# A change to a kernel

A Trainium2 kernel in raw Bass. Each change is traced through the code before it is run; then its result is given, and at the end why.

## The inputs

From the reference program:

~~~python
D_MODEL = 1024
BATCH = 1
SEQ = 512
DEPTH = 1
DEC_BATCH = 8
DEC_SEQ = 8
PAST_LEN = 2048
PAGE_SIZE = 128
N_HEADS = 8
HEAD_DIM = 64
N_KV_HEADS = 2
Q_PER_KV = N_HEADS // N_KV_HEADS
ATTN_WIDTH = N_HEADS * HEAD_DIM
CMP_BLOCK = 64
TOP_K_BLOCKS = 16
WINDOW = 512
WIN_QBLK = 128
SLC_QBLK = 32
FORCE_SCORE = 1.0e4
POOL_WIDTH = D_MODEL - ATTN_WIDTH
POOL_WINDOWS = (2, 4, 8, 16)
N_POOL_GROUPS = len(POOL_WINDOWS)
POOL_GROUP_WIDTH = POOL_WIDTH // N_POOL_GROUPS
POOL_BUF = max(POOL_WINDOWS) - 1
KV_COLS = 2 * N_KV_HEADS * HEAD_DIM
GATE_COLS = 3 * N_HEADS
IN_COLS = ATTN_WIDTH + 3 * KV_COLS + GATE_COLS + POOL_WIDTH
N_EXPERT_GROUPS = 4
EXPERTS_PER_GROUP = 4
N_EXPERTS = N_EXPERT_GROUPS * EXPERTS_PER_GROUP
D_EXPERT = 512
TOP_K_EXPERTS = 2
EPS = 1e-6
NEG = -1e30
kernel_name = 'hymba_nsa_pool_hmoe_step'
~~~

The reference program's inputs, by name, type and shape:

~~~text
x_prompt: float32 [1, 512, 1024]
x_sample: float32 [8, 8, 1024]
cache_cmp_kv: float32 [160, 128, 2, 2, 64]
cache_slc_kv: float32 [160, 128, 2, 2, 64]
state_win_kv: float32 [8, 512, 2, 2, 64]
state_pool: float32 [8, 15, 512]
page_table: int32 [8, 16]
norm1_g: float32 [1024]
w_in: float32 [1024, 1816]
q_norm_g: float32 [64]
k_norm_cmp_g: float32 [64]
k_norm_slc_g: float32 [64]
k_norm_win_g: float32 [64]
cmp_pos_emb: float32 [64, 64]
w_cmp_k: float32 [64, 64, 64]
w_cmp_v: float32 [64, 64, 64]
pool_w: float32 [4, 128, 128]
pool_scale: float32 [512]
w_out: float32 [1024, 1024]
norm2_g: float32 [1024]
w_router_group: float32 [1024, 4]
w_router_expert: float32 [1024, 16]
w_gate: float32 [16, 1024, 512]
w_up: float32 [16, 1024, 512]
w_down: float32 [16, 512, 1024]
~~~

## The kernel

This version passes the check below. Parts that the changes do not touch are left out, as marked.

~~~python
from contextlib import ExitStack
import concourse.bass as bass
import numpy as np
from concourse import mybir
F32 = mybir.dt.float32
I32 = mybir.dt.int32
ACT = mybir.ActivationFunctionType
ALU = mybir.AluOpType
X = mybir.AxisListType.X
P = 128
D = 1024
KC = D // P
SEQ, DB, DS, PAST = 512, 8, 8, 2048
NS = DB * DS
NT = SEQ + NS
TILES = 5
ROWS = [P, P, P, P, NS]
H, HD, KVH, G = 8, 64, 2, 4
PAGES = PAST // P
NPAGES = DB * PAGES
HALF_PAGES = PAGES // 2
NBS = PAST // 64
NBP = SEQ // 64
# ... lines 24 to 28 left out
NE, NG, EPG, DE = 16, 4, 4, 512
# ... lines 30 to 32 left out
SEATS = 96
BERTH = P - SEATS
TRIO = SEATS // BERTH
NJ = NE // (TRIO + 1) * TRIO
FIRST = NE * SEATS
# ... lines 38 to 49 stand in the diff
SIDE = 67
SLOTS = 2 * SIDE
BESIDE = 2 * (SIDE - 1)
NBALL = NPAGES * 2 + NBP
# ... lines 54 to 60 left out
         ("row", P), ("tile", TILES), ("valid", TILES), ("own", H), ("quad", 1)]
def place(h):
    return h % G * KVH + h // G
def routed_at(step):
    return ROUTING.index(step) + 1
def spread(ap, axis, n):
    shape = list(ap.shape)
    shape[axis] = n
# ... lines 69 to 86 left out
def after(m, j):
    return product_order().index((m, j)) + 1
# ... lines 89 to 96 left out
def place_loads():
    idle = [(0, i, s) for i, s in enumerate((2, 3, 4, 5, 1, 0, 6, 7))]
    placed, uses = {}, [0] * 8
    for n, (e, m, done) in enumerate(matrix_loads()):
        idle.sort()
        after, _, slot = idle.pop(0)
# ... lines 103 to 125 left out
DVE_MEAN, DVE_INVERSE, DVE_KEYS, DVE_TURN, DVE_PROMPT, DVE_LOGITS, DVE_PROBS, DVE_SCORE = 1, 2, 4, 4, 5, 7, 9, 11
DVE_PC, DVE_PC_MAX, DVE_PC_SLOPE, DVE_PC_SUM, DVE_PC_SHARE, DVE_MASK, DVE_VALUES, DVE_OWN = 11, 13, 14, 16, 17, 18, 21, 24
ACT_ROOT, ACT_EXP, ACT_PC_EXP, ACT_VALUES, ACT_TURNED = 1, 8, 15, 25, 26
def psum_plan():
    plan, used, nxt = {}, [0] * 8, [0]
    def add(name, bank=None, pool=8):
        if bank is None:
            bank = nxt[0] % pool
# ... lines 134 to 217 left out
        for half in range(2):
# ... lines 219 to 239 left out
def hybrid_step(nc, a, out, scratch):
    with ExitStack() as ctx:
        def sb(name, shape, dt=F32):
            return ctx.enter_context(nc.sbuf_tensor(name, shape, dt))
        def sem(name):
            return ctx.enter_context(nc.semaphore(name))
        def sems(name, n):
            return [sem(f"{name}{i}") for i in range(n)]
        bank = [ctx.enter_context(nc.psum_tensor(f"bank{i}", [P, 512], F32)) for i in range(8)]
        EXPERT_BANKS = (bank[0], bank[1]), (bank[2], bank[3]), (bank[7], bank[3]), bank[4], (bank[5], bank[6])
# ... lines 250 to 267 left out
        def view(t, o, *shape):
            n = int(np.prod(shape))
            v = t[:, o:o + n]
            if len(shape) == 2:
                v = v.rearrange("p (a b) -> p a b", b=shape[1])
            if len(shape) == 3:
                v = v.rearrange("p (a b c) -> p a b c", b=shape[1], c=shape[2])
            return v
        arena = sb("arena", [P, 6 * 4096])
        proj = sb("proj", [P, TILES, COLS])
        xh = sb("xh", [P, TILES, D])
# ... lines 279 to 284 left out
        kTw = sb("kTw", [P, NT])
        KCT = sb("KCT", [P, NBALL])
        VC = sb("VC", [P, 2, P])
# ... lines 288 to 296 left out
        st = sb("st", [P, 96])
        posc = sb("posc", [P, 2])
        kpb = sb("kpb", [P, KVH * NBP])
        ident, ones, upper, gsum, eones = (mats[:, i, :] for i in range(5))
        table, at = {}, 0
# ... lines 302 to 309 left out
        pflat = proj[:, :, :].rearrange("p a b -> p (a b)")
# ... lines 311 to 334 left out
        def chunk_free(eng, r, d):
# ... lines 336 to 340 left out
            else:
                eng.wait_ge(chunk_used, n + 1)
# ... lines 343 to 381 left out
        n2 = [view(qflat, i * D, D) for i in range(2)]
# ... lines 383 to 392 left out
        pair16 = view(kTw, 96, 2, TILES * NE).rearrange("p k (i e) -> p k i e", e=NE)
        pos, ex = (view(kTw, 256 + i * 10, 2, TILES) for i in range(2))
# ... lines 395 to 402 stand in the diff
        r1 = [view(kTw, 480 + i * 5, TILES) for i in range(10)]
        gates1 = sb("gates1", [P, 2, TILES])
        gates2 = sb("gates2", [P, 2, TILES])
        inside = sb("inside", [P, 2, TILES])
        row_i = sb("row_i", [P, 2, 2, TILES], I32)
        slot_i = sb("slot_i", [P, 2, TILES], I32)
        tokid = sb("tokid", [P, TILES], I32)
        idx = sb("idx", [P, NE], I32)
        idx_of_quads = sb("idx_of_quads", [P, QUADS, NJ], I32)
        chosen = view(kTw, 0, TILES + 1, NE)
        blocks = lambda t, n: [t[:, i * P:(i + 1) * P] for i in range(n)]
        picks = blocks(shares[:, :, :].rearrange("p a b -> p (a b)"), 4) + blocks(second[:, :, :].rearrange("p a b -> p (a b)"), 4) \
            + blocks(qTs[:, :, :].rearrange("p a b -> p (a b)"), 2)
# ... lines 416 to 421 stand in the diff
        wslot.append(view(amT[:, :, :].rearrange("p a b -> p (a b)"), 0, 4096))
        wslot.append(view(queries_bias, 0, 4096))
        placed = place_loads()
        xg = [view(pflat, i * D, D) for i in range(2)]
        def chunk_of(row, k):
            return row.rearrange("p (q k) -> p k q", k=KC)[:, k, :]
        def normed(i):
            return n2[i % 2] if i < TILES - 1 else xg[0]
        xgT = [view(pflat, (2 + i) * D, KC, P) for i in range(TRIO)]
        sg = [view(pflat, 5 * D + i * DE, DE) for i in range(TRIO)]
        heT = [view(pflat, 5 * D + (TRIO + i) * DE, DE // P, P) for i in range(2)]
        ytok = [view(pflat, 5 * D + (TRIO + 2) * DE, D), view(queries, 0, D)]
        over_yb = [expert_area(3 * 4096 + k * D, D) for k in range(2)]
        over_idx = sb("over_idx", [P, 1], I32)
        passed = sb("passed", [1, 1], I32)
# ... lines 437 to 443 stand in the diff
        ld_half = sem("first_quarter_of_w_in_loaded")
        ld_c0 = sem("identity_loaded")
# ... lines 446 to 459 left out
        st_out = sem("outputs_stored")
        st_res = sem("results_stored")
# ... lines 462 to 508 left out
        ld_w = sems("expert_matrix_loaded", 8)
        product = sem("expert_product_done")
        down_half = sem("half_of_down_done")
# ... lines 512 to 525 stand in the diff
        o_w = sem("more_matrices_loaded")
        o_x = sem("more_transposed")
        o_xc = sem("more_copied")
# ... lines 529 to 536 left out
        o_yl = sem("more_rows_gathered")
# ... lines 538 to 540 left out
        scattered = sem("tokens_scattered")
        quads_ready = sem("lanes_of_quads_ready")
        blocks_turned = sem("blocks_of_gathered_turned")
# ... lines 544 to 551 stand in the diff
            return k if half == 0 else HALF_PAGES + (k + 1) % HALF_PAGES
        def second_page(half, k):
# ... lines 554 to 560 left out
        def key_buffer_free(eng, t, j):
            n = 10 * t + j - 8
            if n >= 0:
                t0, j0 = n // 10, n % 10
                for name in [("win_s", t0)] if j0 >= 8 else [("slc_s", t0, j0 // 4, half) for half in range(2)]:
                    filled(eng, name)
# ... lines 567 to 572 stand in the diff
            def load_x(i, signal):
                src = a["x_prompt"][0, i * P:(i + 1) * P, :] if i < 4 else a["x_sample"].rearrange("b q d -> (b q) d")
                sp.dma_start(xh[0:ROWS[i], i, :], src).then_inc(signal, 16)
                if i == 4 and signal is ld_x[4]:
                    sp.dma_start(xh[NS:P, i, :], src).then_inc(signal, 16)
            load_x(0, ld_x[0])
            sp.dma_start(ident, a["c_mats"][:, 0, :]).then_inc(ld_c0, 16)
# ... lines 580 to 640 left out
            def store(dst, src, signal=st_out):
                sp.dma_start(dst, src).then_inc(signal, 16)
# ... lines 643 to 692 left out
            for t in range(2, PAIRS):
                filled(sp, ("slc_k", t - 2, 1, 1, 1))
                load_slc(2 * t, 0, 1)
                if t == 2:
# ... lines 697 to 699 left out
                    sp.wait_ge(st_out, 16 * N_OUT)
# ... lines 701 to 720 left out
            def load_matrix(e, m, after):
                slot = placed[e, m][0]
                if m < 2:
                    dst = wslot[slot].rearrange("p (k f) -> p k f", k=KC)
                    src = (a["w_gate"], a["w_up"])[m][e].rearrange("(p k) f -> p k f", p=P)
                else:
                    dst = wslot[slot].rearrange("p (k f) -> p k f", k=DE // P)
                    src = a["w_down"][e].rearrange("(k p) f -> p k f", p=P)
                if after:
                    sp.wait_ge(product, after)
                sp.dma_start(dst, src).then_inc(ld_w[slot], 16)
# ... lines 732 to 739 left out
            with sp.If(crowded(sp)):
                sp.wait_ge(product, after(2, NJ - 1))
                sp.wait_ge(early_added, 1)
                with sp.Fori(0, NE) as e:
                    sp.wait_ge(o_p, e * MORE)
                    for j in range(3):
                        if j < 2:
                            dst = wslot[j].rearrange("p (k f) -> p k f", k=KC)
                            src = (a["w_gate"], a["w_up"])[j][bass.ds(e, 1), :, :].rearrange("a (p k) f -> p (a k) f", p=P)
                        else:
# ... lines 750 to 761 stand in the diff
            def xT(i):
                n = ROWS[i]
# ... lines 764 to 796 left out
            def compress(r, d):
# ... lines 798 to 805 left out
                for par in range(2):
                    rows = slice(64 * par, 64 * par + 64)
# ... lines 808 to 862 left out
            def beside(u):
# ... lines 864 to 867 left out
                if u == PE_LOGITS:
# ... lines 869 to 871 left out
                    for t in range(PAIRS):
                        for s in range(2):
                            b = 2 * t + s
                            for h in range(KVH):
                                rows, q = slice(64 * h, 64 * h + 64), rows_of(s, h)
# ... lines 877 to 923 left out
            def p_scores(u):
# ... lines 925 to 927 left out
                for k in range(KVH):
                    rows = slice(64 * k, 64 * k + 64)
# ... lines 930 to 977 left out
            def scores_of(t, name, keys_at, n):
                opened(pe, name)
                for s in range(2):
                    for h in range(KVH):
                        rows, q = slice(64 * h, 64 * h + 64), rows_of(s, h)
# ... lines 983 to 1185 left out
                last = pe.matmul(ps("idx")[:, 0:NJ], picks[n], tok_at[:, k, i, :], start=n == 0, stop=n == 2 * TILES - 1)
            written(last, "idx")
            more = crowded(pe)
# ... lines 1189 to 1197 left out
            BG, BU, BX, BH, BY = EXPERT_BANKS
# ... lines 1199 to 1211 left out
            def both(j, m, dst, rows, c, start, stop):
                own, shared = (wslot[placed[e, m][0]][:, c] for e in experts_of(j))
                for q in range(TRIO + 1):
                    part = slice(BERTH * q, BERTH * (q + 1))
                    ins = pe.matmul(dst[part, :], rows[:, part], own if q < TRIO else shared, start=start, stop=stop)
                return ins
            def gate_product(j, between):
                pe.wait_ge(xgt_ready, 2 * j + 1 if j < BY_PE else BY_PE + j + 1)
                loaded(j, 0)
                if j >= 2:
                    pe.wait_ge(sg_ready, j - 1)
# ... lines 1223 to 1228 left out
                ins.then_inc(product, 1)
            def up_product(j, between):
# ... lines 1231 to 1233 left out
                for k in range(KC):
                    if k == KC // 2:
                        between()
                    ins = both(j, 1, BU[j % 2][:, :], xgT[j % TRIO][:, k, :], slice(k * DE, (k + 1) * DE), k == 0, k == KC - 1)
                ins.then_inc(product, 1)
            def hidden_T(j):
                pe.wait_ge(he_ready, j + 1)
# ... lines 1241 to 1247 stand in the diff
            def down_product(j, between):
                loaded(j, 2)
                pe.wait_ge(ht_taken, j + 1)
                for half in range(2):
# ... lines 1252 to 1255 left out
                    for k in range(DE // P):
                        c = k * D + half * 512
                        ins = both(j, 2, BY[half][:, :], heT[j % 2][:, k, :], slice(c, c + 512), k == 0, k == DE // P - 1)
# ... lines 1259 to 1265 stand in the diff
            for n, (m, j) in enumerate(order):
# ... lines 1267 to 1272 stand in the diff
                    hidden_T(NJ - 1)
                (gate_product, up_product, down_product)[m](j, between)
            with pe.If(more):
                pe.wait_ge(y_taken, 2 * NJ)
                with pe.Fori(0, NE) as e:
                    with pe.Fori(0, MORE) as t:
# ... lines 1279 to 1291 left out
                        for k in range(DE // P):
                            ins = pe.transpose(BH[:, k * P:(k + 1) * P], sg[0][:, k * P:(k + 1) * P], ident)
                        ins.then_inc(o_ht, 1)
                        pe.wait_ge(o_hc, n + 1)
                        for half in range(2):
                            for k in range(DE // P):
                                c = k * D + half * 512
# ... lines 1299 to 1313 stand in the diff
                filled(sc, name)
                return sc.activation(dst, ps(name)[:, :].rearrange("p (k t) -> p k t", k=4)[:, :, 0:n], ACT.Copy)
            sc.dma_start(g1[:, :], a["norm1_g"].rearrange("(k p) -> p k", p=P), allow_slow_non_contiguous=True).then_inc(ld_g1, 16)
            sc.wait_ge(cleared, 2)
            for i in range(TILES):
# ... lines 1319 to 1321 left out
                sc.activation(view(pflat, 0, D), xh[:, i, :], ACT.Square, accum_out=st[:, i:i + 1]).then_inc(act_sq, 1)
            sc.wait_ge(ms_ready, 1)
            sc.activation(st[:, 16:21], st[:, 8:13], ACT.Sqrt).then_inc(rt_ready, 1)
            sc.wait_ge(ms_ready, 2)
            for c in range(4):
                for i in range(TILES):
                    n = ROWS[i]
                    if (c * TILES + i) % 2 == 0:
                        filled(sc, ("in", c, i))
                        for q in range(2 if i == 4 else 0):
                            r = slice(NS * q, NS * q + NS)
                            last = sc.activation(proj[0:NS, 4, c * WC + q * WH:c * WC + (q + 1) * WH], ps(("in", c, 4))[r, 0:WH], ACT.Copy,
                                                 scale=rstd[r, 0, 4:5])
                        if i < 4:
                            last = sc.activation(proj[0:n, i, c * WC:(c + 1) * WC], ps(("in", c, i))[0:n, 0:WC], ACT.Copy,
                                                 scale=rstd[0:n, 0, i:i + 1])
                        read(last, ("in", c, i))
                if c == 2:
# ... lines 1340 to 1347 left out
                    sc.activation(gate[:, :, :], proj[:, :, CGATE:CGATE + 24], ACT.Exp, scale=-1.0).then_inc(g_exp, 1)
# ... lines 1349 to 1355 left out
            for i in range(TILES):
                n = ROWS[i]
                dst = qT[:, :, i * P:(i + 1) * P] if i < 4 else qTs[:, :, :]
                read(copy4(("qT", i), dst, n), ("qT", i))
            pairs = prompt_pairs()
            def p_exp(u):
# ... lines 1362 to 1364 left out
                for k in range(KVH):
# ... lines 1366 to 1368 left out
                    sc.activation(z, z, ACT.Exp, bias=st[:, m:m + 1], scale=-1.0, accum_out=st[:, d:d + 1]).then_inc(p_e, 1)
            for u in range(AHEAD):
                p_exp(u)
            for u in range(NP + 3):
# ... lines 1373 to 1383 left out
                if w is not None:
# ... lines 1385 to 1388 left out
                    sc.activation(shares[:, :, :], spread(d.rearrange("p (h a) -> p h a", a=1), 2, HD), ACT.Copy).then_inc(p_g, 1)
                w = fourth_at(u, 5)
                if w is not None:
# ... lines 1392 to 1396 left out
                    dst = amT[:, 0:4, i * P:(i + 1) * P] if b == 0 else second[:, :, :]
# ... lines 1398 to 1414 left out
                for r, d in compress_steps(u + 1):
                    if r == 1 and d % 4 == 3:
                        sc.wait_ge(regrouped, regrouped_at(0, HD - 1) + 1)
                        chunk_free(sc, r, d)
                        sc.activation(chunk_out(r, d), chunk_in(d), ACT.Copy).then_inc(by_scalar, 1)
            def exponentials(t):
                d = 72 + 2 * (t % 2)
                sc.wait_ge(s_z, t + 1)
                sc.activation(S[t % 2], S[t % 2], ACT.Exp, bias=st[:, 80:81], scale=-1.0, accum_out=st[:, d:d + 1]).then_inc(s_e, 1)
                sc.wait_ge(w_z, t + 1)
                sc.activation(SN[t % 2], SN[t % 2], ACT.Exp, bias=st[:, 81:82], scale=-1.0, accum_out=st[:, d + 1:d + 2]).then_inc(w_e, 1)
# ... lines 1426 to 1461 left out
            for i in range(TILES):
                n = ROWS[i]
                if i == 4:
# ... lines 1465 to 1467 left out
                    sc.sem_inc(h_moved, 1)
# ... lines 1469 to 1471 left out
                sc.activation(proj[0:n, 0:2, CU:CU + 512], xh[0:n, i, :].rearrange("p (k c) -> p k c", k=2), ACT.Square,
                              accum_out=st[0:n, 8 + i:9 + i]).then_inc(h_sq, 1)
                sc.wait_ge(h_ms, i + 1)
                sc.activation(st[0:n, 16 + i:17 + i], st[0:n, 24 + i:25 + i], ACT.Sqrt).then_inc(h_rt, 1)
# ... lines 1476 to 1481 left out
                sc.dma_start(scratch["n2"][i * P:i * P + n, :], normed(i)[0:n, :]).then_inc(n_stored[i % 2], 16)
            sc.wait_ge(routed, routed_at("exponents"))
# ... lines 1484 to 1486 left out
            def gate_taken(j):
                if j >= TRIO:
                    sc.wait_ge(ht_full, j - TRIO + 1)
                sc.wait_ge(product, after(0, j))
                sc.activation(sg[j % TRIO], BG[j % 2][:, :], ACT.Silu).then_inc(sg_ready, 1)
            def down_taken(j):
                if j >= 2:
                    sc.wait_ge(st_y[j % 2], j // 2 * 32)
                for half in range(2):
                    sc.wait_ge((down_half, product)[half], (j + 1, after(2, j))[half])
                    sc.activation(ytok[j % 2][:, half * 512:(half + 1) * 512], BY[half][:, :], ACT.Copy).then_inc(y_taken, 1)
                    if j + 1 < NJ:
                        c = slice(half * 512, (half + 1) * 512)
                        sc.wait_ge(y_taken, j * 2 + half + 1)
                        sc.dma_start(scratch["y"].rearrange("(r j) d -> r j d", j=NJ - 1)[0:P, j, c], ytok[j % 2][:, c])\
# ... lines 1502 to 1507 stand in the diff
                    down_taken(j)
            with sc.If(more):
                with sc.Fori(0, NE) as e:
                    with sc.Fori(0, MORE) as t:
# ... lines 1512 to 1520 left out
                        for half in range(2):
                            sc.activation(more_rows[:, half * 512:(half + 1) * 512], BY[half][:, :], ACT.Copy).then_inc(o_y, 1)
                        sc.wait_ge(o_y, n * 2 + 2)
                        dst = scratch["more_y"].rearrange("(r e) d -> r e d", e=NE)[bass.ds(t * P, P), bass.ds(e, 1), :]
                        sc.dma_start(dst, more_rows.rearrange("p (a d) -> p a d", a=1)).then_inc(o_st, 16)
        @block.vector
        def _(ve):
            steps = [0]
            def link(ins):
                steps[0] += 1
                ins.then_inc(dve, 1)
                ve.wait_ge(dve, steps[0])
# ... lines 1533 to 1545 left out
            ve.tensor_scalar(st[:, 8:13], st[:, 0:5], 1.0 / D, EPS, ALU.mult, ALU.add).then_inc(ms_ready, 1)
            ve.wait_ge(rt_ready, 1)
            ve.reciprocal(rstd[:, 0, :], st[:, 16:21]).then_inc(ms_ready, 1)
# ... lines 1549 to 1594 left out
            def raw(r):
                for par in range(2):
# ... lines 1597 to 1599 left out
                    for g in range(2):
                        rows = slice(64 * g, 64 * g + 64)
# ... lines 1602 to 1612 left out
            ve.wait_ge(dve, steps[0])
# ... lines 1614 to 1618 left out
            def turned(src, dst, prompt_at, signal, halves=range(2)):
                s4 = src.rearrange("p (g n h) -> p g n h", g=2, h=2)
                pages_at = dst[:, 0:DB * NBS].rearrange("p (g n r) -> p g n r", g=2, r=2)
                for h in halves:
                    for par in range(2):
                        at, of = slice(64 * h, 64 * h + 64), slice(64 * par, 64 * par + 64)
                        ve.tensor_copy(pages_at[at, :, :, par], s4[of, :, 0:NPAGES // 2, h]).then_inc(signal, 1)
                        blocks = s4[of, :, NPAGES // 2:SIDE - 1, h].rearrange("p (a g) n -> p a g n", a=1)
                        to = prompt_at.rearrange("p (a g n r) -> p a g n r", g=2, n=2, r=2)[at, :, :, :, par]
                        ve.tensor_copy(to, spread(blocks, 1, to.shape[1])).then_inc(signal, 1)
            def queries_of_sample(part):
                taken(ve, ("qT", 4))
                for h, half in share([(h, half) for h in range(KVH) for half in range(2)], AHEAD, part):
                    dst = queries[64 * half:64 * half + 64, 0:PAIRS * P].rearrange("p (b k g q) -> p k g b q", k=KVH, g=G, q=DS)[:, h]
# ... lines 1633 to 1637 left out
            def beside(u):
# ... lines 1639 to 1643 left out
                if DVE_INVERSE <= u < DVE_INVERSE + 2:
                    ve.wait_ge(kc_rt, 1)
                    part = slice((u - DVE_INVERSE) * BESIDE, (u - DVE_INVERSE + 1) * BESIDE)
# ... lines 1647 to 1709 left out
                if u == DVE_OWN:
                    filled(ve, "vcT")
                    rows = slice(0, H * NBP)
# ... lines 1713 to 1912 left out
            for i in range(TILES):
# ... lines 1914 to 1920 left out
                def inverse_root():
                    ve.wait_ge(h_sq, i + 1)
                    ve.tensor_scalar(st[0:n, 24 + i:25 + i], st[0:n, 8 + i:9 + i], 1.0 / D, EPS, ALU.mult, ALU.add).then_inc(h_ms, 1)
                    ve.wait_ge(h_rt, i + 1)
                    ve.reciprocal(rstd[0:n, 1, i:i + 1], st[0:n, 16 + i:17 + i]).then_inc(n_ready, 1)
# ... lines 1926 to 1981 left out
            for i in range(TILES):
                for k in range(2):
                    ve.tensor_scalar(picks[2 * i + k], table["row"], row[:, k, i:i + 1], None, ALU.is_equal).then_inc(picks_ready, 1)
# ... lines 1985 to 1987 left out
            ve.sem_inc(routed, 1)
            filled(ve, "idx")
            ve.tensor_copy(idx[:, 0:NJ], ps("idx")[:, 0:NJ]).then_inc(routed, 1)
            ve.tensor_copy(last_token, ps("idx")[:, NJ - 1:NJ])
            read(ve.tensor_copy(seats, ps("idx")[:, 0:NJ]), "idx")
# ... lines 1993 to 1996 left out
            ve.tensor_tensor(r1[6], top[:, 1, :], top[:, 0, :], ALU.subtract).then_inc(routed, 1)
# ... lines 1998 to 2001 left out
            ve.sem_inc(routed, 1)
# ... lines 2003 to 2011 left out
            ve.sem_inc(routed, 1)
            BG, BU, BX, BH, BY = EXPERT_BANKS
# ... lines 2014 to 2018 left out
            def turned_rows(j):
                ve.wait_ge(xg_ld[j % 2], 16 + (j // 2) * QUADS * 16)
                if j >= TRIO:
                    ve.wait_ge(product, after(1, j - TRIO))
                x = xgT[j % TRIO]
                for q in range(QUADS):
                    ve.transpose(x[:, :, q * LANES:(q + 1) * LANES], xg[j % 2][:, q * QD:(q + 1) * QD].rearrange("p (i k) -> p k i", k=KC))\
                        .then_inc(blocks_turned, 1)
# ... lines 2027 to 2033 stand in the diff
                ve.wait_ge(ht_full, j + 1)
# ... lines 2035 to 2052 stand in the diff
            link(ve.scalar_tensor_tensor(slot_f, pos, float(NE), which, ALU.mult, ALU.add))
            link(ve.tensor_copy(slot_i[:, :, :], slot_f))
# ... lines 2055 to 2072 stand in the diff
            for n, (m, j) in enumerate(order):
                if n + 1 < len(order) and order[n + 1][0] == 2:
                    if m == 1 and order[n + 1][1] == j:
                        gathered_rows(0)
                        hidden(j)
                        hidden_taken(j)
                        continue
# ... lines 2080 to 2091 stand in the diff
                        ve.wait_ge(o_x, n + 1)
                        ve.tensor_tensor(xgT[0][:, 4:8, :], BX[1][:, :].rearrange("p (k t) -> p k t", k=4), bc(g2_rows[:, 4:8], P), ALU.mult)\
                            .then_inc(o_xc, 1)
# ... lines 2095 to 2098 left out
                        ve.tensor_copy(heT[0], BH[:, :].rearrange("p (k t) -> p k t", k=4)).then_inc(o_hc, 1)
                for i in range(TILES):
                    m = ROWS[i]
                    ve.wait_ge(o_yl, 32 * (i + 1))
                    for k in range(2):
# ... lines 2104 to 2114 stand in the diff
            def alone(ins, signal):
                n = counts[id(signal)] = counts.get(id(signal), 0) + 1
                ins.then_inc(signal, 1)
                po.wait_ge(signal, n)
            alone(po.memset(st[:, :], 0.0), cleared)
# ... lines 2120 to 2141 left out
            def store_windows(b):
                po.wait_ge(ld_win_state[b % 4], 16 * (b // 4 + 1))
                dst = out["new_win_kv_sample"][b].rearrange("q c h d -> q (c h d)")
                po.dma_start(dst[0:120, :], wst[b % 4][8:P, 0, :]).then_inc(st_win[b % 4], 16)
                po.dma_start(dst[120:504, :].rearrange("(n p) c -> p n c", p=P), wst[b % 4][:, 1:4, :]).then_inc(st_win[b % 4], 16)
# ... lines 2147 to 2208 left out
            po.wait_ge(routed, routed_at("indices"))
            po.wait_ge(n_stored[0], 48)
            po.wait_ge(n_stored[1], 32)
            for j in range(BY_PE):
                po.indirect_dma_start(xg[j % 2], None, scratch["n2"], bass.IndirectOffsetOnAxis(idx[:, j:j + 1], 0))\
# ... lines 2214 to 2219 stand in the diff
                    po.wait_ge(blocks_turned, QUADS * (j - 2 * BY_PE + 1))
# ... lines 2221 to 2227 stand in the diff
            po.wait_ge(blocks_turned, QUADS * (NJ - BY_PE))
            for i in range(TILES):
                n = ROWS[i]
# ... lines 2231 to 2237 stand in the diff
                    n = ROWS[i]
                    for k in range(2):
                        po.indirect_dma_start(scratch["tokens"], bass.IndirectOffsetOnAxis(slot_i[0:n, k, i:i + 1], 0),
                                              tokid[0:n, i:i + 1], None).then_inc(scattered, 16)
                po.wait_ge(scattered, 16 * 2 * TILES)
                with po.Fori(0, NE) as e:
                    with po.Fori(0, MORE) as t:
# ... lines 2245 to 2251 left out
                        po.wait_ge(early_added, 1)
# ... lines 2253 to 2256 left out
                for i in range(TILES):
                    m = ROWS[i]
                    if i:
                        po.wait_ge(o_add, 2 * i)
# ... lines 2261 to 2266 stand in the diff
            po.wait_ge(st_pool, 16 * (1 + DB))
N_C1 = 16 * (1 + 3 + 2 + 4 + 2 + 1 + 2)
N_OUT = 3 + 3 + DB
def tables():
# ... lines 2271 to 2320 left out
    for g, w in enumerate(WINDOWS):
# ... lines 2322 to 2329 left out
        row = np.arange(120)
# ... lines 2331 to 2353 left out
def kernel(**inputs):
# ... lines 2355 to 2358 left out
    for name, value in [(n, inputs[n]) for n in _INS] + list(tables().items()):
        value = np.ascontiguousarray(value)
        arrays[f"in_{name}"] = value
        ins[name] = nc.dram_tensor(f"in_{name}", value.shape, mybir.dt.from_np(value.dtype), kind="ExternalInput").ap()
    for name, shape in _OUTS:
        outs[name] = nc.dram_tensor(f"out_{name}", shape, F32, kind="ExternalOutput").ap()
# ... lines 2365 to 2370 stand in the diff
    return tuple(r.results[0][f"out_{name}"] for name, _ in _OUTS)
~~~

## The check

Each version is built for the chip and then run in the instruction-level simulator with its race detector on. The run must end, and the outputs must be finite and agree with the reference within bounds. A version can fail by a data race, a semaphore race, a deadlock, NaN or inf, wrong values, a read of memory that it has not written, or a refusal by the build. The simulator fills memory that was never written with NaN and refuses most reads of bytes that still belong to an earlier tile. The race detector takes semaphore waits and drains, with what follows from them, as order. Queue order serves between TensorE's matmuls and transposes, except in the row-tile case below; on another engine it does not order a compute instruction's write after an earlier compute instruction's read, whatever the distance. It also counts as data races, when nothing orders them, two engines on one PSUM bank and 32-partition quadrant, reads included; two matmuls from different row tiles of one tiling mode into one bank and quadrant; and two Pool instructions in which different Q7 cores both read or both write the same 16 partitions, the cores being counted from each operand's start partition. A wait on an engine's compute instruction covers its earlier compute instructions. Most reads of SBUF or PSUM bytes last written under another tensor's name are refused, padding included.

## Change 1, to the kernel above

~~~diff
--- before.py
+++ after.py
@@ -38,12 +38,13 @@
 EARLY = (NJ - 1) * P
 QUADS, LANES = 4, P // 4
 QD = D // QUADS
-ROUTING = ("counts", "indices", "exponents", "quads", "last_shares", "places")
+ROUTING = ("counts", "indices", "exponents", "quads", "last_shares", "places", "seat_indices")
 BY_PE = 2
 EPS = 1e-6
 NEG = -1e30
-WARM = (1, 1, 3, 3, 3)
-FINAL = (0, 1, 2, 3, 4, 7, 5)
+WARM = (1, 1, 3, 3, 2)
+FINAL = (0, 1, 2, 3)
+UNUSED = 1024
 AHEAD = 3
 TINY = 1.1754943508222875e-38
 PAIRS = 4
@@ -395,8 +396,11 @@
         slot_f = view(kTw, 276, 2, TILES)
         last_hot = view(kTw, 300, 2, TILES)
         is_last = view(kTw, 310, 2, TILES)
-        last_token, last_share = view(kTw, 320, 1), view(kTw, 321, 1)
-        last_at = view(kTw, 322, TILES)
+        last_columns = view(kTw, 300, 2, 2 * TILES)
+        last_token, last_share, last_used = view(kTw, 320, 1), view(kTw, 321, 1), view(kTw, 322, 1)
+        last_at, last_shift = view(kTw, 323, 1), view(kTw, 324, 1)
+        not_last = view(kTw, 544, 2, TILES)
+        by_token = view(kTw, 554, TILES, 4)
         over_f = view(kTw, 286, 2, TILES)
         in_fourth, base, late, job, row, beyond, which = (view(kTw, 330 + i * 10, 2, TILES) for i in range(7))
         r4 = [view(kTw, 400 + i * 20, TILES, NG) for i in range(4)]
@@ -416,6 +420,8 @@
         lanes_of, seats = view(queries, 512, QUADS, P), view(kTw, 532, NJ)
         tok_at = view(pflat, 8960, 2, TILES * NJ).rearrange("p k (i e) -> p k i e", e=NJ)
         nmax = sb("nmax", [1, 1], I32)
+        seat_table = sb("seat_table", [P, 4])
+        seat_idx = sb("seat_idx", [P, 2], I32)
         def expert_area(o, *shape):
             return view(arena, (SLC + o) % (6 * 4096), *shape)
         wslot = [expert_area(i * 4096, 4096) for i in range(6)]
@@ -437,7 +443,8 @@
         at_last = [placed[e, m][0] for e in experts_of(NJ - 1) for m in range(3)]
         spare = [wslot[s] for s in range(8) if s not in at_last]
         yb = [[view(spare[i // 2], (i % 2 * 2 + k) * D, D) for k in range(2)] for i in range(4)] + [xg]
-        spot = blocks(pflat[:, 8704:8960], 2) + blocks(KCT[:, 0:2 * P], 2) + blocks(VC[:, 0, :], 1)
+        same_token, token_diagonal, spot_of_sample = pflat[:, 8704:8704 + P], pflat[:, 8704 + P:8960], VC[:, 0, 0:NS]
+        seat_rows, other_rows = (view(pflat, (2 + i) * D, D) for i in range(2))
         more_rows = expert_area(5 * 4096, D)
         ld_x = sems("x_loaded", TILES)
         ld_win = sems("w_in_loaded", 2)
@@ -512,14 +519,14 @@
         xg_ld = sems("tokens_gathered", 2)
         xt_full = sem("gathered_transposed")
         xgt_ready = sem("gathered_copied")
-        sg_ready = sem("silu_ready")
+        sg_ready = sem("silu_and_scaled_seat_rows_ready")
         he_ready = sem("hidden_ready")
         ht_full = sem("hidden_transposed")
         ht_taken = sem("hidden_copied")
         y_taken = sem("expert_rows_copied")
         st_y = sems("expert_rows_stored", 2)
         y_ld = sems("expert_rows_gathered", TILES)
-        y_ready = sem("result_halves_ready")
+        y_ready = sem("result_rows_ready")
         o_idx = sem("more_idx_loaded")
         o_passed = sem("more_idx_passed")
         o_xg = sem("more_tokens_gathered")
@@ -544,8 +551,9 @@
         picks_ready = sem("slot_onehots_ready")
         early_added = sem("gathered_rows_added")
         last_full = sem("last_shares_and_products_full")
+        ld_seat = sem("seat_tables_and_rows_moved")
         routed = sem("routing_step_done")
-        last_ready = sem("last_spread_ready")
+        last_ready = sem("last_seat_matrices_ready")
         def rows_of(s, h):
             return slice(64 * s + 32 * h, 64 * s + 32 * h + 32)
         def first_page(half, k):
@@ -567,6 +575,8 @@
         def crowded(eng):
             eng.wait_ge(routed, routed_at("counts"))
             return eng.value_load(nmax[:, :], min_val=0, max_val=NT) > SEATS
+        def uncrowded(eng):
+            return eng.value_load(nmax[:, :], min_val=0, max_val=NT) < SEATS + 1
         block = ctx.enter_context(nc.Block())
         @block.sync
         def _(sp):
@@ -750,12 +760,13 @@
                             dst = wslot[j].rearrange("p (k f) -> p k f", k=DE // P)
                             src = a["w_down"][bass.ds(e, 1), :, :].rearrange("a (k p) f -> p (a k) f", p=P)
                         sp.dma_start(dst, src).then_inc(o_w, 16)
-            for n in range(2 * TILES):
-                i, c = n % TILES, slice(n // TILES * 512, (n // TILES + 1) * 512)
-                sp.wait_ge(y_ready, n + 1)
-                dst = out["y_prompt"][0, i * P:(i + 1) * P, c] if i < 4 else out["y_sample"].rearrange("b q d -> (b q) d")[:, c]
-                sp.dma_start(dst, xh[0:ROWS[i], i, c]).then_inc(st_res, 16)
-            sp.wait_ge(st_res, 32 * TILES)
+            for i in range(TILES - 1):
+                sp.wait_ge(y_ready, i + 1)
+                sp.dma_start(out["y_prompt"][0, i * P:(i + 1) * P, :], xh[:, i, :]).then_inc(st_res, 16)
+            sp.wait_ge(y_ready, TILES + 3)
+            sp.dma_start(out["y_sample"].rearrange("b q d -> (b q) d"), xh[0:NS, TILES - 1, :]).then_inc(st_out, 16)
+            sp.wait_ge(st_res, 16 * (TILES - 1))
+            sp.wait_ge(st_out, 16 * (N_OUT + 1))
         @block.tensor
         def _(pe):
             pe.wait_ge(ld_c0, 16)
@@ -1241,7 +1252,7 @@
                 if j:
                     pe.wait_ge(ht_taken, j)
                 else:
-                    pe.wait_ge(last_ready, 1)
+                    pe.wait_ge(last_ready, 3)
                 for k in range(DE // P):
                     ins = pe.transpose(BH[:, k * P:(k + 1) * P], sg[j % TRIO][:, k * P:(k + 1) * P], ident)
                 ins.then_inc(ht_full, 1)
@@ -1259,7 +1270,8 @@
                     ins.then_inc((down_half, product)[half], 1)
             pe.wait_ge(routed, routed_at("last_shares"))
             for n in range(2 * TILES):
-                last = pe.matmul(BH[:, 0:1], picks[n], last_hot[:, n % 2, n // 2:n // 2 + 1], start=n == 0, stop=n == 2 * TILES - 1)
+                c = n % 2 * TILES + n // 2
+                last = pe.matmul(BH[:, 0:2], picks[n], last_columns[:, :, c], start=n == 0, stop=n == 2 * TILES - 1)
             last.then_inc(last_full, 1)
             gathered_T(0)
             order = product_order()
@@ -1267,6 +1279,9 @@
                 def between():
                     if (m, j) == (0, 0):
                         gathered_T(1)
+                    if n == 2:
+                        pe.wait_ge(last_ready, 2)
+                        pe.matmul(BH[:, P:2 * P], ones, token_diagonal, start=True, stop=True).then_inc(last_full, 1)
                     if n + 1 < len(order) and order[n + 1][0] == 2 and order[n + 1][1] < NJ - 1:
                         hidden_T(order[n + 1][1])
                 if (m, j) == (2, NJ - 1):
@@ -1299,15 +1314,11 @@
                                 ins = pe.matmul(BY[half][:, :], heT[0][:, k, :], wslot[2][:, c:c + 512], start=k == 0, stop=k == DE // P - 1)
                         ins.then_inc(o_p, 1)
                 pe.wait_ge(o_y, 2 * NE * MORE)
-            pe.wait_ge(last_ready, TILES)
-            for n in range(2 * TILES):
-                i, half = n % TILES, n // TILES
-                if i == 0:
+            for n, (stationary, rows) in enumerate(((same_token, P), (spot_of_sample, NS))):
+                for half in range(2):
                     pe.wait_ge(y_taken, 2 * NJ - 1 + half)
-                if n >= 7:
-                    pe.wait_ge(y_ready, n - 6)
-                pe.matmul(bank[FINAL[n % 7]][0:ROWS[i], :], spot[i][:, 0:ROWS[i]], ytok[(NJ - 1) % 2][:, half * 512:(half + 1) * 512],
-                          start=True, stop=True).then_inc(last_full, 1)
+                    pe.matmul(bank[FINAL[2 * n + half]][0:rows, :], stationary, ytok[(NJ - 1) % 2][:, half * 512:(half + 1) * 512],
+                              start=True, stop=True).then_inc(last_full, 1)
         @block.scalar
         def _(sc):
             def copy4(name, dst, n):
@@ -1502,6 +1513,9 @@
                             .then_inc(st_y[j % 2], 16)
             more = crowded(sc)
             for m, j in product_order():
+                if (m, j) == (0, NJ - 1):
+                    sc.wait_ge(ld_seat, 48)
+                    sc.activation(seat_rows, seat_rows, ACT.Copy, scale=seat_table[:, 2:3]).then_inc(sg_ready, 1)
                 if m == 0:
                     gate_taken(j)
                 if m == 2:
@@ -2027,7 +2041,7 @@
                 ve.wait_ge(blocks_turned, QUADS * (j - BY_PE + 1))
                 ve.tensor_tensor(x, x, bc(g2_rows[:, :], P), ALU.mult).then_inc(xgt_ready, 1)
             def hidden(j):
-                ve.wait_ge(sg_ready, j + 1)
+                ve.wait_ge(sg_ready, j + 1 + (j == NJ - 1))
                 ve.wait_ge(product, after(1, j))
                 ve.tensor_tensor(sg[j % TRIO], sg[j % TRIO], BU[j % 2][:, :], ALU.mult).then_inc(he_ready, 1)
             def hidden_taken(j):
@@ -2035,18 +2049,33 @@
                 if j >= 2:
                     ve.wait_ge(product, after(2, j - 2))
                 ve.tensor_copy(heT[j % 2], BH[:, :].rearrange("p (k t) -> p k t", k=DE // P)).then_inc(ht_taken, 1)
-            def last_spread():
+            def last_seats():
                 ve.wait_ge(last_full, 1)
-                link(ve.tensor_copy(last_share, BH[:, 0:1]))
-                for i in range(TILES):
-                    ve.tensor_scalar(spot[i], table["row"], last_at[:, i:i + 1], last_share, ALU.is_equal, ALU.mult)\
-                        .then_inc(last_ready, 1)
+                ve.tensor_copy(last_share, BH[:, 0:1])
+                link(ve.tensor_copy(last_used, BH[:, 1:2]))
+                link(ve.scalar_tensor_tensor(last_shift, last_token, -float(UNUSED), last_used, ALU.add, ALU.mult))
+                link(ve.tensor_scalar(seat_idx[:, 0:1], last_shift, float(UNUSED), None, ALU.add))
+                ve.tensor_scalar(spot_of_sample, table["row"][:, 0:NS], last_at, last_share, ALU.is_equal, ALU.mult).then_inc(last_ready, 1)
+                ve.tensor_scalar(token_diagonal, ident, last_token, None, ALU.mult).then_inc(last_ready, 1)
+            def seats_of_same_token():
+                ve.wait_ge(last_full, 2)
+                ve.tensor_scalar(same_token, BH[:, P:2 * P], last_token, last_share, ALU.is_equal, ALU.mult).then_inc(last_ready, 1)
+            def seat_indices():
+                ve.wait_ge(ld_seat, 32)
+                ve.tensor_copy(seat_idx[:, 1:2], seat_table[:, 0:1]).then_inc(routed, 1)
             def gathered_rows(i):
                 n = ROWS[i]
                 ve.wait_ge(y_ld[i], 32)
                 for k in range(2):
                     link(ve.scalar_tensor_tensor(xh[0:n, i, :], yb[i][k][0:n, :], gates1[0:n, k, i:i + 1], xh[0:n, i, :],
                                                  ALU.mult, ALU.add))
+            def other_row_added():
+                ve.wait_ge(ld_seat, 64)
+                link(ve.scalar_tensor_tensor(seat_rows, other_rows, seat_table[:, 1:2], seat_rows, ALU.mult, ALU.add))
+            def last_half_added(x, n, half):
+                part = x[:, half * 512:(half + 1) * 512]
+                ve.wait_ge(last_full, 3 + 2 * n + half)
+                ve.tensor_tensor(part, bank[FINAL[2 * n + half]][0:part.shape[0], :], part, ALU.add).then_inc(y_ready, 1)
             gathered(0)
             link(ve.tensor_tensor(pair16, hot, over_k(wide("expert", NE)), ALU.mult))
             link(ve.tensor_reduce(which, pair16, X, ALU.add))
@@ -2055,18 +2084,26 @@
             link(ve.scalar_tensor_tensor(over_f, row, NJ - 1.0, job, ALU.mult, ALU.add))
             link(ve.tensor_tensor(over_f, over_f, is_last, ALU.subtract))
             link(ve.tensor_scalar(row_i[:, 0], over_f, EARLY - 1.0, None, ALU.min))
+            link(ve.tensor_scalar(not_last, is_last, -1.0, 1.0, ALU.mult, ALU.add))
+            other = by_token[:, :, 0]
+            link(ve.tensor_tensor(other, over_f[:, 0], over_f[:, 1], ALU.subtract))
+            link(ve.tensor_tensor(other, other, not_last[:, 0], ALU.mult))
+            link(ve.tensor_tensor(other, other, over_f[:, 1], ALU.add))
+            link(ve.tensor_scalar(other, other, EARLY - 1.0, None, ALU.min))
+            ve.tensor_copy(by_token[:, :, 2], st[:, 16:16 + TILES])
+            ve.memset(by_token[:, :, 3], 0.0)
             link(ve.tensor_scalar(over_f, slot_f, -float(FIRST), None, ALU.add))
             link(ve.tensor_scalar(row_i[:, 1], over_f, 0.0, None, ALU.max))
             link(ve.tensor_scalar(inside[:, :, :], over_f, 0.0, None, ALU.is_lt))
-            ve.sem_inc(routed, 1)
             link(ve.tensor_tensor(gates1[:, :, :], gates2[:, :, :], inside[:, :, :], ALU.mult))
             link(ve.tensor_tensor(gates2[:, :, :], gates2[:, :, :], gates1[:, :, :], ALU.subtract))
-            link(ve.tensor_scalar(is_last, is_last, -1.0, 1.0, ALU.mult, ALU.add))
-            link(ve.tensor_tensor(gates1[:, :, :], gates1[:, :, :], is_last, ALU.mult))
-            link(ve.tensor_scalar(last_at, table["tile"], -1.0, last_token, ALU.mult, ALU.add))
-            last_spread()
+            link(ve.tensor_tensor(gates1[:, :, :], gates1[:, :, :], not_last, ALU.mult))
+            link(ve.tensor_tensor(by_token[:, :, 1], gates1[:, 0, :], gates1[:, 1, :], ALU.add))
+            ve.sem_inc(routed, 1)
+            link(ve.tensor_scalar(last_at, table["tile"][:, TILES - 1:TILES], -1.0, last_token, ALU.mult, ALU.add))
+            last_seats()
             gathered(1)
-            more = crowded(ve)
+            more, calm = crowded(ve), uncrowded(ve)
             ve.wait_ge(xgt_ready, 2 * BY_PE)
             turned_rows(BY_PE)
             order = product_order()
@@ -2080,12 +2117,25 @@
                     hidden_taken(order[n + 1][1])
                 if m == 1:
                     hidden(j)
+                if n == 2:
+                    seats_of_same_token()
                 if m == 2 and j + TRIO < NJ:
                     turned_rows(j + TRIO)
-            for i in range(1, TILES):
-                gathered_rows(i)
-            ve.sem_inc(early_added, 1)
+                if (m, j) == (2, NJ - 2 * TRIO):
+                    seat_indices()
+            forked = steps[0]
+            with ve.If(calm):
+                ve.sem_inc(y_ready, 1)
+                for i in range(1, TILES - 1):
+                    gathered_rows(i)
+                    ve.sem_inc(y_ready, 1)
+                other_row_added()
+            joined, steps[0] = steps[0], forked
             with ve.If(more):
+                for i in range(1, TILES):
+                    gathered_rows(i)
+                ve.sem_inc(dve, joined + 2 - steps[0])
+                ve.sem_inc(early_added, 1)
                 with ve.Fori(0, NE) as e:
                     with ve.Fori(0, MORE) as t:
                         n = e * MORE + t
@@ -2104,11 +2154,15 @@
                         ve.scalar_tensor_tensor(xh[0:m, i, :], over_yb[k][0:m, :], gates2[0:m, k, i:i + 1], xh[0:m, i, :],
                                                 ALU.mult, ALU.add).then_inc(o_add, 1)
                         ve.wait_ge(o_add, 2 * i + k + 1)
-            for n in range(2 * TILES):
-                i, half = n % TILES, n // TILES
-                x = xh[0:ROWS[i], i, half * 512:(half + 1) * 512]
-                ve.wait_ge(last_full, n + 2)
-                ve.tensor_tensor(x, bank[FINAL[n % 7]][0:ROWS[i], :], x, ALU.add).then_inc(y_ready, 1)
+                ve.sem_inc(y_ready, TILES - 1)
+                ve.wait_ge(o_yl, 32 * TILES + 16)
+            steps[0] = joined
+            for half in range(2):
+                last_half_added(seat_rows, 0, half)
+            with ve.If(calm):
+                gathered_rows(TILES - 1)
+            for half in range(2):
+                last_half_added(xh[0:NS, TILES - 1, :], 1, half)
         @block.gpsimd
         def _(po):
             counts = {}
@@ -2214,6 +2268,13 @@
                     .then_inc(xg_ld[j % 2], 16)
             po.wait_ge(routed, routed_at("quads"))
             for j in range(BY_PE, NJ):
+                if j == NJ // 2:
+                    po.wait_ge(routed, routed_at("places"))
+                    po.dma_start(scratch["by_token"].rearrange("(i p) c -> p i c", p=P), by_token).then_inc(ld_seat, 16)
+                if j == NJ // 2 + 1:
+                    po.wait_ge(ld_seat, 16)
+                    po.indirect_dma_start(seat_table[:, :], None, scratch["by_token"], bass.IndirectOffsetOnAxis(idx[:, NJ - 1:NJ], 0))\
+                        .then_inc(ld_seat, 16)
                 if j < 2 * BY_PE:
                     po.wait_ge(xt_full, 2 * (j - BY_PE) + 2)
                 else:
@@ -2221,7 +2282,11 @@
                 for q in range(QUADS):
                     po.indirect_dma_start(xg[j % 2][:, q * QD:(q + 1) * QD], None, scratch["n2"].rearrange("n (a c) -> (n a) c", a=QUADS),
                                           bass.IndirectOffsetOnAxis(idx_of_quads[:, q, j:j + 1], 0)).then_inc(xg_ld[j % 2], 16)
-            po.wait_ge(routed, routed_at("places"))
+            po.wait_ge(product, after(1, NJ - 2))
+            po.wait_ge(ld_seat, 32)
+            po.indirect_dma_start(seat_rows, None, scratch["n2"], bass.IndirectOffsetOnAxis(idx[:, NJ - 1:NJ], 0)).then_inc(ld_seat, 16)
+            po.wait_ge(routed, routed_at("seat_indices"))
+            po.wait_ge(ld_seat, 48)
             po.wait_ge(st_y[0], 32 * (NJ // 2))
             po.wait_ge(st_y[1], 32 * (NJ // 2 - 1))
             po.wait_ge(product, after(2, NJ - 2))
@@ -2231,7 +2296,10 @@
                 for k in range(2):
                     po.indirect_dma_start(yb[i][k][0:n, :], None, scratch["y"], bass.IndirectOffsetOnAxis(row_i[0:n, 0, k, i:i + 1], 0))\
                         .then_inc(y_ld[i], 16)
-            with po.If(crowded(po)):
+                if i == TILES - 2:
+                    po.indirect_dma_start(other_rows, None, scratch["y"], bass.IndirectOffsetOnAxis(seat_idx[:, 1:2], 0)).then_inc(ld_seat, 16)
+            more = crowded(po)
+            with po.If(more):
                 po.wait_ge(ld_zero, 16 * 5)
                 po.wait_ge(ld_c1, N_C1)
                 for i in range(TILES):
@@ -2261,6 +2329,16 @@
                     for k in range(2):
                         po.indirect_dma_start(over_yb[k][0:m, :], None, scratch["more_y"],
                                               bass.IndirectOffsetOnAxis(row_i[0:m, 1, k, i:i + 1], 0)).then_inc(o_yl, 16)
+            po.wait_ge(st_res, 16 * (TILES - 1))
+            y_rows = out["y_prompt"].rearrange("b s d -> (b s) d")
+            with po.If(more):
+                po.wait_ge(ld_seat, 64)
+                po.indirect_dma_start(seat_rows, None, y_rows, bass.IndirectOffsetOnAxis(seat_idx[:, 0:1], 0),
+                                      bounds_check=SEQ - 1, oob_is_err=False).then_inc(o_yl, 16)
+            po.wait_ge(y_ready, TILES + 1)
+            po.indirect_dma_start(y_rows, bass.IndirectOffsetOnAxis(seat_idx[:, 0:1], 0), seat_rows, None,
+                                  bounds_check=SEQ - 1, oob_is_err=False).then_inc(ld_seat, 16)
+            po.wait_ge(ld_seat, 80)
             for s in st_win:
                 po.wait_ge(s, 64)
             po.wait_ge(st_out, 16 * N_OUT)
@@ -2365,6 +2443,7 @@
     scratch = {"n2": nc.dram_tensor("normed_rows", (NT, D), F32).ap(),
                "tokens": nc.dram_tensor("token_of_slot", (NE * CAP, 1), I32).ap(),
                "y": nc.dram_tensor("expert_rows", (EARLY, D), F32).ap(),
+               "by_token": nc.dram_tensor("seat_table_by_token", (TILES * P, 4), F32).ap(),
                "more_y": nc.dram_tensor("more_expert_rows", (NE * MORE * P, D), F32).ap()}
     hybrid_step(nc, ins, outs, scratch)
     r = run_bass_kernel_spmd(nc, [arrays], core_ids=[0])
~~~

### Trace

1. The diff, in order.
- Constants: `ROUTING` gains `"seat_indices"`; `WARM`'s last entry goes 3 to 2; `FINAL` becomes banks 0 to 3; `UNUSED = 1024`.
- kTw views: `last_columns` 300-319, scalars 320-324, `not_last` 544-553, `by_token` 554-573.
- New SBUF: `seat_table` and `seat_idx`. `same_token` and `token_diagonal` lie in pflat 8704-8959, `spot_of_sample` in VC, and `seat_rows`/`other_rows` over xgT[0]/xgT[1].
- Semaphores: new `ld_seat`; `sg_ready`, `y_ready`, `last_ready` and `last_full` get new counts.
- sp: four whole-tile stores, then the sample store on `st_out`.
- PE: a two-column share matmul, a `ones` matmul at n == 2, four final matmuls.
- Scalar: scales `seat_rows` at (0, NJ-1).
- Vector: seat matrices, table columns, `If(calm)`/`If(more)` with `steps` forked.
- Pool: table store, seat gathers, final scatter into y_prompt. A DRAM scratch of (640, 4) is added.

2. Constants. TRIO = 96/32 = 3, NJ = 12, EARLY = 1408. Does a kTw view collide? r1 ends at 530, `seats` holds 532-543, `not_last` 544-553, `by_token` 554-573, and kTw has 576 columns. Scalars 320-324 stop below `in_fourth` at 330. No overlap.

3. Share matmul. `c = n % 2 * TILES + n // 2` selects last_hot[k, i] at column c and is_last[k, i] ten columns on. The old code overwrote `is_last`; the new one writes `not_last`, so the PE read of `is_last` meets no late write on printed lines. BH[:, 0:2] yields share and used. `(last_token - 1024) * used + 1024` gives the token or 1024, and both the unused value and sample tokens (512 up) exceed bound 511. Arithmetic holds.

4. Same-token matrix. `token_diagonal` is diag(token); `ones` as stationary puts token[n] on every partition. `same_token[p, n]` is share[p] where tokens agree. A token seated twice in the last job gets the full sum in both seats, so the two scatter writes carry identical rows. The DMA rule in the Trainium skill (DMA: Bandwidth & Descriptors) on repeated scatter indices says one writer's data is kept; both are the same. Whether the detector objects to this within one DMA is not stated.

5. BH order. The share matmul gives last_full 1; Vector copies columns 0 and 1 and links the second copy, whose wait covers the first. `last_ready` 1 is `spot_of_sample`, 2 is `token_diagonal`. PE at n == 2 waits 2 and writes BH[:, 128:256], giving last_full 2; Vector reads it for last_ready 3, and `hidden_T(0)` waits 3. No PE write overlaps a Vector read in bank 4.

6. Can that chain deadlock? Vector runs `hidden_taken(order[n + 1][1])` before the `if n == 2` call. If order[3] were (2, 0), Vector would wait ht_full 1 while PE's `hidden_T(0)` waited for last_ready 3, a cycle. If the order opens (0,0), (1,0), (0,1), (1,1), (2,0), the transpose falls at n == 3 and nothing cycles. The body of `product_order` is left out. The printed special case for (1, 11) followed by (2, 11) fixes the tail, not the head. This stays open and counts as the main risk.

7. Silu counts. Gates 0 to 10 give 11, the seat scaling 12, gate 11 gives 13; `hidden(11)` waits 11 + 1 + 1 = 13. `gate_product` waits at most sg_ready 10, so the extra increment disturbs no wait.

8. Seat buffers. On the uncrowded path xgT[0] last serves job 9 and xgT[1] job 10. Pool waits `after(1, NJ - 2)`, past both ups, before gathering. Scalar waits ld_seat 48. `other_rows` is issued after Pool's wait for 48 and after both st_y waits, 192 and 160, so scratch y is complete for jobs 0 to 10.

9. ld_seat as one counter: 16 table, 32 seat_table, 48 seat_rows, 64 other_rows, 80 scatter. Could a later DMA fill an earlier wait? Each is issued after Pool has waited for the previous total, and the scatter after y_ready 6, which follows Vector's wait for 64 when calm; when crowded Pool waits for 64 itself. Closed.

10. Table contents. All four columns of `by_token` are written; the unlinked copy and memset precede linked instructions whose waits cover them, then `sem_inc(routed)`. "places" is 6 and "seat_indices" 7. Seat indices at (2, 6) need ld_seat 32, issued in Pool's trip j = 7; trip 6 needs blocks_turned 12, reached by `turned_rows(4)` at (2, 1). No cycle. Column 0 chooses the k that is not last; column 1 is the masked gate sum; column 2 is the root that turns n2 back into h.

11. Fork of `steps`. Calm: 3 x 2 + 1 = 7 links, joined = f + 7, then two more for tile 4, f + 9. More: 8 links and `sem_inc(dve, f + 9 - (f + 8))` = 1, also f + 9. Equal.

12. `y_ready`: calm 1 + 3 = 4, crowded 4; seat halves make 6, sample halves 8. sp waits 1 to 4 and then 8, Pool 6. `st_res` 64 precedes both the crowded read of y_rows and the scatter, so DRAM stores are ordered. Crowded `o_yl` 176: the extra gather comes after st_res, hence after all 160.

13. `st_out` now gains one. Pool waits 16 * N_OUT; could the sample store fill it? sp itself has `sp.wait_ge(st_out, 16 * N_OUT)` inside the earlier pair loop, before that store, so the first 14 are complete.

14. Final PSUM: banks 0 to 3 last served gates and ups 10 and 11; PE's earlier he_ready and ht_taken waits, with sg_ready behind them, order those reads. last_full 3 to 6 match `3 + 2 * n + half`. Per-bank use is single, so no bank is refilled.

15. `early_added` is now raised only under `more`; its printed waits on sp and Pool are also there. Removing the unconditional raise strands nobody.

16. Weighing: values, counts and buffer lifetimes agree. The riskiest new access is PE's write of BH at n == 2, closed against hidden transposes by `pe.wait_ge(last_ready, 3)`. The remaining doubt is the unseen head of the product order, which would make a deadlock if (2, 0) came fourth. No printed line proves it, so a pass is forecast with that reservation.

Verdict before the run: it passes the check (chance of passing: 64 in 100).

### Result

The version passed the check.

## Why change 1 passed

A near version deadlocked:

~~~text
DeadlockException: Deadlock detected!
simulate(): machine quiescent with 6 timeline(s) still parked — deadlock:
  Core 0: DVE waits for an instruction of its own.
  The program has branches, so an instruction said to be still to come may never run.
  Core 0: DVE is stuck at I-8619 (TensorScalarPtr, kernel.py:2070): dve_step (Sem155) is 139 and must be >= 147. DVE I-8619 (TensorScalarPtr, kernel.py:2070) would add 1, but DVE is stuck at it.
  Core 0: ACT is stuck at I-11050 (EventSemaphore): barrier_Pool_Activation_PE_DVE_SP_release (Sem97) is 0 and must be >= 1. PL I-11059 (EventSemaphore) would add 4, but comes 1 instruction after I-11058, where PL is stuck.
[cut]
~~~

From that version to this one:

~~~diff
--- before.py
+++ after.py
@@ -2124,4 +2124,5 @@
                 if (m, j) == (2, NJ - 2 * TRIO):
                     seat_indices()
+            forked = steps[0]
             with ve.If(calm):
                 ve.sem_inc(y_ready, 1)
@@ -2130,7 +2131,9 @@
                     ve.sem_inc(y_ready, 1)
                 other_row_added()
+            joined, steps[0] = steps[0], forked
             with ve.If(more):
                 for i in range(1, TILES):
                     gathered_rows(i)
+                ve.sem_inc(dve, joined + 2 - steps[0])
                 ve.sem_inc(early_added, 1)
                 with ve.Fori(0, NE) as e:
@@ -2154,4 +2157,5 @@
                 ve.sem_inc(y_ready, TILES - 1)
                 ve.wait_ge(o_yl, 32 * TILES + 16)
+            steps[0] = joined
             for half in range(2):
                 last_half_added(seat_rows, 0, half)
~~~

A passing run leaves the order intact on the paths that it took. The most fragile place is Vector's `steps`, which Python advances through both branches while the chip runs one. `link` then waits for `steps[0]` on `dve`.

Let f be the count before the branches. The calm branch makes 3 x 2 + 1 = 7 links, the crowded one 4 x 2 = 8. Without the fork, the first link of the later `gathered_rows(TILES - 1)` waits for f + 7 + 8 + 1 = f + 16, while an uncrowded run has reached f + 8. The message shows that gap of 8: `dve_step` is 139 and must be 147, so f = 131. The stuck instruction is likely the second `scalar_tensor_tensor` there, holding the first one's wait.

`joined, steps[0] = steps[0], forked` and `steps[0] = joined` put the waits at f + 8 and f + 9 after the calm branch. For the crowded branch, `ve.sem_inc(dve, joined + 2 - steps[0])` adds 1 to f + 8, giving the same f + 9. Without the fork its first link would wait for f + 8 with f + 1 reached (not run).

The rule comes from the code and the message: a wait counts only increments that run.

The trace in hindsight. The forecast was right. Step 11 decided it: recounted, calm gives 7 links and crowded 8, and both paths end at f + 9, as it says. Step 14's account of the banks holds for the uncrowded path only: under `more` the extra jobs use bank 3 again, as `BX[1]`, after gates and ups 10 and 11. Step 6 rested on the left-out `product_order`; the pass shows that its feared cycle, with (2, 0) fourth, does not occur. Step 4's doubt about the detector and repeated scatter indices is settled only as far as the run's tokens had repeats, which is not printed. Step 16 named the `BH` write as riskiest, while the near version broke at the step 11 count. The crowded branch's end at f + 9 is not confirmed by the near run, which took the calm path; its gap of 8 is the crowded branch's 8 links, counted but not run.

To carry over. When a Python counter supplies semaphore waits across runtime branches, restore it to the fork value for each branch, and check for each path that the increments run equal the value awaited after the join.
